# A change to a kernel

A Trainium2 kernel in raw Bass. Each change is traced through the code before it is run; then its result is given, and at the end why.

## The inputs

From the reference program:

~~~python
D_MODEL = 1024
BATCH = 1
SEQ = 256
DEPTH = 1
DEC_BATCH = 8
DEC_SEQ = 1
PAST_LEN = 2048
PAGE_SIZE = 128
HEAD_DIM = 64
D_RWKV = D_MODEL
N_HEADS = D_RWKV // HEAD_DIM
D_DECAY_LORA = 64
D_AAA_LORA = 64
D_GATE_LORA = 128
GN_EPS = 64e-5
D_CONV = D_MODEL
CONV_WIDTH = 31
LN_EPS = 1e-5
N_EXPERTS = 64
N_GROUPS = 8
TOPK_GROUPS = 4
TOP_K = 8
D_EXPERT = 256
D_SHARED = 256
ROUTED_SCALE = 2.5
MOE_BLOCK = 256
RMS_EPS = 1e-6
O_R = 0
O_K = O_R + D_RWKV
O_V = O_K + D_RWKV
O_W = O_V + D_RWKV
O_A = O_W + D_DECAY_LORA
O_G = O_A + D_AAA_LORA
C_RWKV = O_G + D_GATE_LORA
O_GLU = C_RWKV
O_MIX = O_GLU + 2 * D_CONV
C_IN = O_MIX + 2 * D_MODEL
kernel_name = 'rwkv7_conformer_conv_moe_hybrid_step'
~~~

The reference program's inputs, by name, type and shape:

~~~text
x_prompt: float32 [1, 256, 1024]
x_sample: float32 [8, 1, 1024]
state_wkv: float32 [1, 8, 16, 64, 64]
state_shift: float32 [1, 8, 1024]
state_conv: float32 [1, 8, 30, 1024]
norm1_g: float32 [1, 1024]
w_in: float32 [1, 1024, 7424]
mu_shift: float32 [1, 3328]
w0: float32 [1, 1024]
w_decay_up: float32 [1, 64, 1024]
a0: float32 [1, 1024]
a_up: float32 [1, 64, 1024]
g_up: float32 [1, 128, 1024]
k_k: float32 [1, 1024]
k_a: float32 [1, 1024]
r_k: float32 [1, 16, 64]
gn_g: float32 [1, 1024]
gn_b: float32 [1, 1024]
conv_w: float32 [1, 31, 1024]
conv_b: float32 [1, 1024]
cln_g: float32 [1, 1024]
cln_b: float32 [1, 1024]
w_out: float32 [1, 1024, 1024]
norm2_g: float32 [1, 1024]
w_router: float32 [1, 1024, 64]
e_bias: float32 [1, 64]
w_gate: float32 [1, 64, 1024, 256]
w_up: float32 [1, 64, 1024, 256]
w_down: float32 [1, 64, 256, 1024]
ws_gate: float32 [1, 1024, 256]
ws_up: float32 [1, 1024, 256]
ws_down: float32 [1, 256, 1024]
normf_g: float32 [1024]
~~~

## The kernel

This version passes the check below. Parts that the changes do not touch are left out, as marked.

~~~python
import numpy as np
from contextlib import ExitStack
import concourse.bass as bass
from concourse import mybir
F32 = mybir.dt.float32
U32 = mybir.dt.uint32
I32 = mybir.dt.int32
ALU = mybir.AluOpType
ACT = mybir.ActivationFunctionType
AX = mybir.AxisListType
D = 1024
NP = 256
NS = 8
NT = NP + NS
NCOL = NP + 2 * NS
KT = D // 128
NG = 4
CH = 64
NCH = NP // CH
NU = 2 * NCH
CW = 31
QD = D // 4
# ... lines 23 to 30 stand in the diff
UNIT_OF = [u for u in range(NU_E) for _ in range(FIRST_OF[u], FIRST_OF[u + 1])]
LIGHT = [UNITS[UNIT_OF[n]] == 'T' and n > FIRST_OF[UNIT_OF[n]] for n in range(NE)]
RANK = [n if n < NSTATIC else NSTATIC + sum(LIGHT[NSTATIC:n]) if LIGHT[n]
        else NSTATIC + NLIGHT + sum(not x for x in LIGHT[NSTATIC:n]) for n in range(NE)]
assert sorted(RANK) == list(range(NE))
MAXPASS = (NT + STRIP + SLOTS - 1) // SLOTS
NOROW = 16384
GN_EPS, LN_EPS, RMS_EPS = 64e-5, 1e-5, 1e-6
EXP_M05 = float(np.exp(-0.5))
LEVELS = (2, 4, 8, 16, 32)
C_R, C_K, C_V, C_LORA = 0, D, 2 * D, 3 * D
C_GLU_A = 3 * D + 256
C_GLU_B = C_GLU_A + D
C_MIX_A = C_GLU_A + 2 * D
C_MIX_B = C_MIX_A + D
GROUP_SECTIONS = (C_R, C_K, C_V, C_GLU_B, C_GLU_A, C_MIX_A, C_MIX_B)
NSEC = len(GROUP_SECTIONS)
NZ = 2 * NSEC
RKV_DONE = [[0], [1], [2, 3], [4, 5]]
VECS = ('mu_shift', 'w0', 'a0', 'k_k', 'k_a', 'r_k', 'gn_g', 'gn_b', 'conv_b', 'cln_g', 'cln_b')
VROWS = {'mu_shift': 26}
VOFF, _n = {}, 0
for _v in VECS:
    VOFF[_v] = _n
    _n += VROWS.get(_v, KT)
NVEC = _n
def constants():
    p = np.arange(128)
    t = p % 64
    parts = {}
    parts['ident'] = np.eye(128)
    parts['rms_eps'] = np.full((128, 1), RMS_EPS)
    parts['ones'] = np.ones((128, 128))
    s = np.arange(64)
    parts['before'] = p[:, None] < p[None, :]
    parts['slot'] = np.tile(np.arange(SLOTS * MAXPASS)[None, :], (128, 1))
    parts['token'] = p[:, None] + 128 * np.arange(3)[None, :] - NOROW
    tok = p[:, None] + 128 * np.arange(3)[None, :]
    parts['row_valid'] = tok < NT
    parts['row_pad'] = tok >= NT
    parts['gn_eps'] = np.full((128, 1), GN_EPS)
    parts['ln_eps'] = np.full((128, 1), LN_EPS)
    parts['rank_of'] = np.tile(np.array(RANK)[None, :], (128, 1))
    parts['light'] = np.tile(STRIP * np.array(LIGHT)[None, :], (128, 1))
    parts['count_row'] = np.tile(NE * (s[None, :] >= NSTATIC), (128, 1))
    parts['count_col'] = NE * (t[:, None] >= NSTATIC)
    parts['expert_col'] = t[:, None]
    n_late = len(parts)
    parts['same_head'] = (p[:, None] // 64 == p[None, :] // 64)
    parts['eye_st'] = (t[:, None] == s[None, :])
    parts['upper'] = np.concatenate([t[:, None] < s[None, :], t[:, None] <= s[None, :]], 1)
    low1 = (t[:, None] // 2 == s[None, :] // 2) & (t[:, None] % 2 == 1) & (s[None, :] % 2 == 0)
    up1 = (t[:, None] // 2 == s[None, :] // 2) & (t[:, None] % 2 == 0) & (s[None, :] % 2 == 1)
    parts['pair_low'], parts['pair_up'] = low1, up1
    for m in LEVELS:
        parts[f'level{m}'] = ((t[:, None] // (2 * m) == s[None, :] // (2 * m))
                              & (t[:, None] // m % 2 == 1) & (s[None, :] // m % 2 == 0))
    off, cols = {}, 0
    for k, v in parts.items():
        off[k] = (cols, cols + v.shape[1])
        cols += v.shape[1]
    return np.concatenate([np.asarray(v, np.float32) for v in parts.values()], 1), off, off[list(parts)[n_late]][0]
CONST_ARRAY, CONST_OFF, NKEEP = constants()
NCONST = CONST_ARRAY.shape[1]
def layer_step(nc, A, out, stop=9):
    ctx = ExitStack()
    with ctx:
        def sb(name, shape, dt=F32):
            return ctx.enter_context(nc.sbuf_tensor(name, shape, dt))
        def sem(name):
            return ctx.enter_context(nc.semaphore(name))
        class Arena:
            def __init__(self, base, start, end):
                self.base, self.at, self.end = base, start, end
            def take(self, *dims):
                n = int(np.prod(dims))
                ap = self.base[:, self.at:self.at + n]
                self.at += n
                assert self.at <= self.end, (self.at, self.end)
                names = 'abcd'[:len(dims)]
# ... lines 111 to 115 left out
        big = sb("big", [128, TOTAL])
# ... lines 117 to 119 left out
        xrow = keep.take(3, D)
        grow = keep.take(D)
        stat = keep.take(16)
# ... lines 123 to 131 left out
        F = Arena(big, front0, TOTAL)
# ... lines 133 to 168 left out
        TP = F.take(3, NP)
# ... lines 170 to 205 left out
        names = """
          small_in x_in vec_in late_in wout_in hx_in sst_in qv_in os_in dve_chain act_chain xn_ready
# ... lines 208 to 214 left out
        S = {n: sem(n) for n in names}
# ... lines 216 to 224 left out
            def link(ins, name):
                note(ins, name)
                eng.wait_ge(S[name], cnt[name])
            return note, link
        def settle(eng):
            eng.sem_inc(S['passed'], 1)
        def wait(eng, name, k):
            if k > 0:
                eng.wait_ge(S[name], k)
        def z_kind(n):
            if n == 0:
                return 'dve'
            if n == 1:
                return 'dve'
            i = (n - 2) % NZ
            return 'act' if i in (6, 7) or i >= 10 else 'dve'
        def z_wait_free(eng, n):
            if n >= 2:
                kind = z_kind(n - 2)
                eng.wait_ge(S[f'z_free_{kind}'], sum(z_kind(m) == kind for m in range(n - 1)))
        vcol = lambda name, j: VC[:, VOFF[name] + j:VOFF[name] + j + 1]
        mucol = lambda i: VC[:, VOFF['mu_shift'] + i:VOFF['mu_shift'] + i + 1]
        w_in = A['w_in'][0].rearrange("(k p) c -> p k c", p=128)
        halves = ((0, 64), (64, 128))
        PASS = NE * SLOTS
        xg = nc.dram_tensor("xg", (NT, D), F32).ap()
        yrows = nc.dram_tensor("yrows", ((MAXPASS - 1) * PASS, D), F32).ap()
        NSLOT = 5
        SHARED_SLOT = 3
        NXE, NYE, NIX, NGT = 2, 2, 8, 6
        ring0 = TOTAL - NSLOT * 3 * 2048
        assert P2.at <= ring0, (P2.at, ring0)
        E = Arena(big, moe0, ring0)
        x2p = E.take(3, D)
        x2T = E.take(KT, NT)
        hs0 = E.at
        hsh = E.take(2, NT)
        sgs = E.take(2, NT)
        shs = big[:, hs0:hs0 + D]
        scm = E.take(9 * NE)
        sc, rp, MK = (scm[:, 3 * NE * i:3 * NE * i + 3 * NE].rearrange("p (t e) -> p t e", t=3) for i in range(3))
        PGT = scm[:, 0:NT]
        bi, bm = (E.take(3, NE) for _ in range(2))
        keyr, below = bi[:, 0, :], bi[:, 1, :]
        m8 = E.take(24, 8)
        gs, gm, gpen = (E.take(3, 8) for _ in range(3))
        m8b = E.take(3, 8)
        den = E.take(3)
        PG, PGP = (E.take(3, 2, NE) for _ in range(2))
        posm, gate = PG[:, :, 0, :], PG[:, :, 1, :]
        posp, gatep = PGP[:, :, 0, :], PGP[:, :, 1, :]
        perm = E.take(2, NE)
        keyc, rank, ccol = (E.take(1) for _ in range(3))
        ids = E.take(NE).bitcast(I32)
        cntr = E.take(NE)
        cntf, cnti = E.take(1), E.take(1).bitcast(I32)
        OH = [E.take(3, 2 * SLOTS) for _ in range(2)]
        OHg = E.take(3, 2 * SLOTS)
        code = m8.rearrange("p a b -> p (a b)").rearrange("p (t e) -> p t e", t=3)
        code8, gate8 = E.take(3, 8), E.take(3, 8)
        rowf = E.take(3, 8)
        gate8l = E.take(3, 8)
        rowl = E.take(3, 8).bitcast(U32)
        xeT = [E.take(KT, 2 * SLOTS) for _ in range(2)]
        hid = [E.take(FE) for _ in range(2)]
        hT = [E.take(2, 2 * SLOTS) for _ in range(2)]
        idxu = E.take(NIX).bitcast(U32)
        xe = [x2p[:, i, :] for i in range(NXE)]
        ye = [x2p[:, 2, :], E.take(D)]
        xq = E.take(QD)
        wsd = E.take(2, D)
        GT = [x2T.rearrange("p k n -> p (k n)")[:, NT * i:NT * i + NT] for i in range(NGT)]
        E8 = xeT[1].rearrange("p k n -> p (k n)")[:, 0:8 * NE].rearrange("p (a e) -> p a e", a=8)
        comb_q = ps[0][:, 128:128 + QD]
        slot_w = []
        for i in range(NSLOT):
            W_ = Arena(big, ring0 + i * 6144, ring0 + (i + 1) * 6144)
            slot_w.append((W_.take(2, KT, FE), W_.take(2, D)))
        back = big[:, ring0:ring0 + 24 * D].rearrange("p (t j d) -> p t j d", t=3, j=8)
        ps_gt = ps[0][:, 128:512]
        ps_idx, ps_x, ps_gu, ps_ht, ps_y = ps[0], (ps[1], ps[2]), (ps[3], ps[4]), ps[5], (ps[6], ps[7])
        ps_rt, ps_pos, ps_pgt, ps_perm = ps[0], ps[1], ps[2], ps[3]
        ps_sh, ps_sd = (ps[4], ps[5], ps[6], ps[7]), ps[5][:, 256:512]
        xe1, ye1, oh1 = xe[0], ye[0], OH[0][:, :, 0:SLOTS]
        xeT1 = xeT[0].rearrange("p k n -> p (k n)")[:, 0:KT * SLOTS].rearrange("p (k n) -> p k n", k=KT)
        hid1 = hid[0][:, 0:2 * SLOTS]
        hT1 = hT[0].rearrange("p j n -> p (j n)")[:, 0:2 * SLOTS].rearrange("p (j n) -> p j n", j=2)
        for n in """wgu_in wd_in""".split():
            for i in range(NSLOT):
                S[f'{n}{i}'] = sem(f'{n}{i}')
        for i in range(NXE):
            S[f'gath{i}'] = sem(f'gath{i}')
        for n in """
          idx_mm idx_ready xtr_mm x2_out ov_gath passed ov_out code_ready sum_ready ov_sum og_ready g_mm g_ready cb_mm cb_sum back_in ov_pe ov_act ov_dve
          sc_ready2 grow_in wr_in wsd_in h2_ready h2std_ready x2_ready x2t_mm x2t_ready rt_mm sc_ready
          mk_ready pos_mm cnt_ready shg_mm shs_ready shh_ready shd_mm shy_ready oh_ready xet_ready h_mm
          rows_out sig_ready hid_ready htr_mm ht_ready yx_mm ye_act ov_w fin_std fin_ready fin_out rout_ready
          pgt_mm pgt_ready perm_ready perm_mm perm_out
        """.split():
            S[n] = sem(n)
        def load_item(sp, part, slot, src):
            if part < 2:
                dst, ap = slot_w[slot][0][:, part], src.rearrange("(p k) f -> p k f", k=KT)
            else:
                dst, ap = slot_w[slot][1], src.rearrange("(p j) d -> p j d", j=2)
            sp.dma_start(dst, ap).then_inc(S[('wgu_in', 'wgu_in', 'wd_in')[part] + str(slot)], 16)
        def expert_w(part, e):
            name = ('w_gate', 'w_up', 'w_down')[part]
            if isinstance(e, int):
                return A[name][0, e]
            return A[name][0, bass.ds(e, 1)].rearrange("a r c -> (a r) c")
        TAIL = (0, 2, 1)
        LAST = NU_E - 1
        def members(u):
            return range(FIRST_OF[u], FIRST_OF[u + 1])
        def strips(u):
            n = FIRST_OF[u]
            if UNITS[u] == 'P':
                return ((0, SLOTS, n), (SLOTS, SLOTS, n + 1))
            return ((0, STRIP, n), (STRIP, STRIP, n), (2 * STRIP, STRIP, n + 1), (3 * STRIP, STRIP, n + 2))
        def filled(n):
            return n // NSLOT + 1 + (n % NSLOT == SHARED_SLOT)
        def filled_down(n):
            return n // NSLOT + 1
        DOWN_AT, NDOWN = 4, 9
        COMB = ((2, 0), (0, 0), (0, 1), (1, 0), (1, 1))
        NC = len(COMB)
        def comb_bank(q, n):
            return ps[(0, 1, 2, 3, 5)[n] if q == LAST else (0, 1, 2, 1, 2)[n]][:, :]
        def moe_sp(sp):
            for part, n in enumerate(('ws_gate', 'ws_up')):
                load_item(sp, part, SHARED_SLOT, A[n][0])
            for e in range(3):
                for part in range(3):
                    load_item(sp, part, e, expert_w(part, e))
            load_item(sp, 2, 3, expert_w(2, 3))
            sp.wait_ge(S['h2_ready'], 8)
            load_item(sp, 0, 4, expert_w(0, 4))
            sp.wait_ge(S['x2_ready'], 3)
            sp.dma_start(grow, A['normf_g'].rearrange("(a d) -> a d", a=1).partition_broadcast(128)) \
              .then_inc(S['grow_in'], 16)
            sp.dma_start(xg[0:NP, :].rearrange("(t p) d -> p t d", p=128), x2p[:, 0:2, :]).then_inc(S['x2_out'], 16)
            sp.dma_start(xg[NP:NT, :], x2p[0:NS, 2, :]).then_inc(S['x2_out'], 16)
            load_item(sp, 1, 4, expert_w(1, 4))
            sp.dma_start(wsd, A['ws_down'][0].rearrange("(j p) d -> p j d", p=128)).then_inc(S['wsd_in'], 16)
            sp.wait_ge(S['mk_ready'], 1)
            load_item(sp, 2, 4, expert_w(2, 4))
            sp.wait_ge(S['shg_mm'], 4)
            load_item(sp, 0, 3, expert_w(0, 3))
            load_item(sp, 1, 3, expert_w(1, 3))
            sp.wait_ge(S['perm_out'], 1)
            which = {}
            for u in range(NU_E):
                after = [n for n in members(u) if n + NSLOT < NE]
                for n in after:
                    m = n + NSLOT
                    which[m] = m if m < NSTATIC else sp.value_load(ids[0:1, m:m + 1], min_val=0, max_val=NE - 1)
                if after:
                    sp.wait_ge(S['h_mm'], u + 1)
                for n in after:
                    load_item(sp, 0, n % NSLOT, expert_w(0, which[n + NSLOT]))
                    load_item(sp, 1, n % NSLOT, expert_w(1, which[n + NSLOT]))
                behind = [n for n in members(u - 1) if n + NSLOT < NE] if u else []
                if behind:
                    sp.wait_ge(S['yx_mm'], u)
                for n in behind:
                    load_item(sp, 2, n % NSLOT, expert_w(2, which.pop(n + NSLOT)))
            sp.wait_ge(S['cnt_ready'], 1)
            count = sp.value_load(cnti[0:1, 0:1])
            with sp.If(count > SLOTS):
                for c in range(1, MAXPASS):
                    with sp.If(count > SLOTS * c):
                        if c == 1:
                            sp.wait_ge(S['yx_mm'], NU_E)
# ... lines 399 to 413 left out
            for n, t in enumerate(TAIL):
                sp.wait_ge(S['fin_ready'], n + 1)
                dst = out['y_p'][0, 128 * t:128 * t + 128, :] if t < 2 else out['y_s'][:, 0, :]
                sp.dma_start(dst, xrow[0:tile_rows(t), t, :]).then_inc(S['fin_out'], 16)
# ... lines 418 to 420 left out
        def moe_pe(pe, note, mm):
            def turn_raw(t):
                r = tile_rows(t)
                pe.wait_ge(S['h2_ready'], (2, 8, 6)[t])
                for k in range(KT):
                    ins = nc.tensor.transpose(B[2 * t + k // 4][:, 128 * (k % 4):128 * (k % 4) + r],
                                              xrow[0:r, t, k:D:KT], ident[0:r, 0:r])
                    if k % 4 == 3:
                        note(ins, 'x2t_mm')
            def turn_tokens(t):
                r = tile_rows(t)
                pe.wait_ge(S['x2_ready'], 1 + (0, 2, 1)[t])
                for k in range(KT):
                    ins = nc.tensor.transpose(B[2 * t + k // 4][:, 128 * (k % 4):128 * (k % 4) + r],
                                              x2p[0:r, t, 128 * k:128 * k + 128], ident[0:r, 0:r])
# ... lines 436 to 495 left out
            def index(q):
# ... lines 497 to 500 left out
                note(lists(2 * SLOTS, q % NIX, OH[q % 2]), 'idx_mm')
# ... lines 502 to 516 left out
            def turn(q):
                pe.wait_ge(S[f'gath{q % NXE}'], 16 * (q // NXE + 1))
                wait(pe, 'cb_sum', NC * (q - 2))
                for h in range(2):
                    wait(pe, 'xet_ready', 2 * q - 1 + h)
                    for k in range(4 * h, 4 * h + 4):
                        ins = nc.tensor.transpose(ps_x[h][:, 128 * (k % 4):128 * (k % 4) + 128],
                                                  xe[q % NXE][:, 128 * k:128 * k + 128], ident)
# ... lines 525 to 570 left out
            def turn_gates(q):
# ... lines 572 to 574 left out
                pe.wait_ge(S['idx_ready'], min(q + 4, NU_E))
# ... lines 576 to 579 left out
            def combine(q):
                pe.wait_ge(S['g_ready'], min(q + 2, NU_E))
                pe.wait_ge(S['idx_ready'], min(q + 6, NU_E))
                pe.wait_ge(S['ye_act'], 2 * q + 2)
                pe.wait_ge(S['xet_ready'], 2 * min(q + 3, NU_E))
                for n, (t, h) in enumerate(COMB):
                    r = tile_rows(t)
                    i = NC * q
                    if t == 2:
                        wait(pe, 'cb_sum', i - NC + 1)
                        for k in range(4):
                            ins = mm(comb_q[32 * k:32 * k + NS, :], GT[q % NGT][:, NP:NT],
                                     ye[q % NYE][:, QD * k:QD * k + QD])
                    else:
                        wait(pe, 'cb_sum', i if q == LAST else i + n - 1 if n > 2 else i - 2 + n)
                        ins = mm(comb_bank(q, n), GT[q % NGT][:, 128 * t:128 * t + r],
                                 ye[q % NYE][:, 512 * h:512 * h + 512])
                    note(ins, 'cb_mm')
            for q in range(NU_E):
                if q + 3 < NU_E:
# ... lines 600 to 615 left out
                if q + 1 < NU_E:
# ... lines 617 to 622 left out
            with pe.If(count > SLOTS):
                for c in range(1, MAXPASS):
                    with pe.If(count > SLOTS * c):
                        if c == 1:
                            pe.wait_ge(S['ye_act'], 2 * NU_E)
                        with pe.Fori(0, NE) as e:
                            n = (c - 1) * NE + e + 1
                            pe.wait_ge(S['ov_dve'], 5 * n - 4)
                            lists(SLOTS, 0, oh1).then_inc(S['ov_pe'], 1)
                            pe.wait_ge(S['ov_gath'], 16 * n)
                            settle(pe)
                            for k in range(KT):
                                ins = nc.tensor.transpose(ps_x[0][:, SLOTS * k:SLOTS * k + SLOTS],
                                                          xe1[0:SLOTS, 128 * k:128 * k + 128], ident[0:SLOTS, 0:SLOTS])
# ... lines 637 to 656 left out
        def moe_act(act, note, link, fn):
            def squares(t):
                r = tile_rows(t)
                act.wait_ge(S['h2_ready'], (2, 8, 6)[t])
                link(fn(x2p[0:r, t, :], xrow[0:r, t, :], ACT.Square, accum_out=stat[0:r, 9 + t:10 + t]), 'act_chain')
                note(fn(stat[0:r, 12 + t:13 + t], stat[0:r, 9 + t:10 + t], ACT.Sqrt, scale=1.0 / D,
# ... lines 663 to 673 left out
            turned_tokens(1, 2)
            turned_tokens(2, 1)
            act.wait_ge(S['rt_mm'], 1)
            act.wait_ge(S['sc_ready'], 1)
            act.wait_ge(S['x2_ready'], 3)
            for t in range(3):
                r = tile_rows(t)
                note(fn(sc[0:r, t, :], ps_rt[0:r, 64 * t:64 * t + 64], ACT.Sigmoid, scale=stat[0:r, 6 + t:7 + t]),
                     'sc_ready2')
            for n, t in enumerate(TAIL):
                turned_tokens(3 + n, t)
            act.wait_ge(S['shg_mm'], 1)
            note(fn(sgs[:, 0, :], ps_sh[0][:, 0:NT], ACT.Sigmoid), 'shs_ready')
            act.wait_ge(S['pgt_mm'], 1)
            note(fn(PGT, ps_pgt[:, 0:NT], ACT.Copy), 'pgt_ready')
            act.wait_ge(S['shg_mm'], 3)
            note(fn(sgs[:, 1, :], ps_sh[1][:, 0:NT], ACT.Sigmoid), 'shs_ready')
            def turned(q):
                for h in range(2):
                    act.wait_ge(S['xtr_mm'], 2 * q + h + 1)
                    if h == 0:
                        wait(act, 'h_mm', q - 1)
                    note(fn(xeT[q % 2][:, 4 * h:4 * h + 4, :].rearrange("p k n -> p (k n)"), ps_x[h][:, :], ACT.Copy),
                         'xet_ready')
            def sigma(q):
                act.wait_ge(S['h_mm'], q + 1)
                wait(act, 'htr_mm', q - 1)
                note(fn(hid[q % 2], ps_gu[q % 2][:, 0:FE], ACT.Sigmoid), 'sig_ready')
            def hidden_turned(q):
                act.wait_ge(S['htr_mm'], q + 1)
                wait(act, 'yx_mm', q - 1)
                note(fn(hT[q % 2].rearrange("p j n -> p (j n)"), ps_ht[:, 0:FE], ACT.Copy), 'ht_ready')
            def store(q):
                act.wait_ge(S['yx_mm'], q + 1)
                if q >= NYE:
                    act.wait_ge(S['cb_mm'], NC * (q - NYE + 1))
                if q == 0:
                    act.wait_ge(S['x2_out'], 32)
                for h in range(2):
                    note(fn(ye[q % NYE][:, 512 * h:512 * h + 512], ps_y[h][:, :], ACT.Copy), 'ye_act')
            turned(0)
            for q in range(NU_E):
                if q == DOWN_AT + NDOWN - 1:
                    act.wait_ge(S['shd_mm'], NDOWN)
                    for i in range(4):
                        note(fn(shs[0:NS, QD * i:QD * i + QD], ps_sd[32 * i:32 * i + NS, :], ACT.Copy), 'shs_ready')
                if q:
                    hidden_turned(q - 1)
                if q == LAST:
                    store(q - 1)
                sigma(q)
                if q == 4:
                    act.wait_ge(S['cnt_ready'], 1)
                    count = act.value_load(cnti[0:1, 0:1])
                if q + 1 < NU_E:
                    turned(q + 1)
                if 0 < q < LAST:
                    store(q - 1)
            hidden_turned(LAST)
            store(LAST)
            with act.If(count > SLOTS):
                for c in range(1, MAXPASS):
                    with act.If(count > SLOTS * c):
                        with act.Fori(0, NE) as e:
                            n = (c - 1) * NE + e + 1
                            act.wait_ge(S['ov_pe'], 4 * n - 2)
                            fn(xeT1.rearrange("p k n -> p (k n)"), ps_x[0][:, 0:KT * SLOTS], ACT.Copy) \
                                .then_inc(S['ov_act'], 1)
                            act.wait_ge(S['ov_pe'], 4 * n - 1)
                            fn(hid1, ps_gu[0][:, 0:2 * SLOTS], ACT.Sigmoid).then_inc(S['ov_act'], 1)
                            act.wait_ge(S['ov_pe'], 4 * n)
                            fn(ye1[0:SLOTS, 0:512], ps_y[0][0:SLOTS, :], ACT.Copy).then_inc(S['ov_act'], 1)
                            act.wait_ge(S['ov_act'], 3 * n)
                            act.wait_ge(S['ov_dve'], 5 * n)
                            act.dma_start(yrows[bass.ds(e * SLOTS + PASS * (c - 1), SLOTS), :], ye1[0:SLOTS, :]) \
                                .then_inc(S['ov_out'], 16)
                            act.wait_ge(S['ov_out'], 16 * n)
            act.wait_ge(S['cb_sum'], NC * LAST + 1)
            for k in range(4):
                note(fn(shs[0:NS, QD * k:QD * k + QD], xq[32 * k:32 * k + NS, :], ACT.Copy), 'shs_ready')
            for n, t in enumerate(TAIL):
                r = tile_rows(t)
                act.wait_ge(S['sum_ready'], n + 1)
                link(fn(x2p[0:r, t, :], xrow[0:r, t, :], ACT.Square, accum_out=stat[0:r, t:t + 1]), 'act_chain')
                note(fn(stat[0:r, 3 + t:4 + t], stat[0:r, t:t + 1], ACT.Sqrt, scale=1.0 / D,
                        bias=K['rms_eps'][0:r, :]), 'fin_std')
        def moe_dve(dve, note, link, v):
            M, AD = ALU.mult, ALU.add
            chain = 'dve_chain'
            dve.wait_ge(S['hx_in'], 16 * 6)
            dve.wait_ge(S['shift_out'], 32)
            dve.wait_ge(S['grow_in'], 16)
            def residual(t):
                dve.wait_ge(S['wo_mm'], TAIL.index(t) + 1)
                if t < 2:
                    for h in range(2):
                        note(v.tensor_tensor(xrow[:, t, 512 * h:512 * h + 512], B[2 * t + h][:, :],
                                             hrow_x[:, t, 512 * h:512 * h + 512], AD), 'h2_ready')
                else:
                    for i in range(4):
                        at = slice(32 * i, 32 * i + NS)
                        note(v.tensor_tensor(xrow[0:NS, 2, QD * i:QD * i + QD], B[4][at, 0:QD], hq_x[at, :], AD),
                             'h2_ready')
            def normed(t):
                r = tile_rows(t)
                dve.wait_ge(S['h2std_ready'], (1, 3, 2)[t])
                link(v.reciprocal(stat[0:r, 6 + t:7 + t], stat[0:r, 12 + t:13 + t]), chain)
                link(v.scalar_tensor_tensor(
                    out=x2p[0:r, t, :].rearrange("q (k p) -> q p k", k=KT),
                    in0=xrow[0:r, t, :].rearrange("q (p k) -> q p k", k=KT), scalar=stat[0:r, 6 + t:7 + t],
                    in1=grow[0:r, :].rearrange("q (p k) -> q p k", k=KT), op0=M, op1=M), 'x2_ready')
            dve.wait_ge(S['wr_in'], 48)
            link(v.tensor_tensor(wr, wr, gcol.unsqueeze(2).broadcast_to([128, KT, NE]), M), chain)
            residual(0)
            normed(0)
            residual(2)
            residual(1)
            normed(2)
            normed(1)
            v.memset(PGP, 1e6)
            v.memset(perm, 0.0)
            note(v.memset(sc, 0.0), 'sc_ready')
            dve.wait_ge(S['sc_ready2'], 3)
            link(v.tensor_tensor(bi, sc, ebias.unsqueeze(1).broadcast_to([128, 3, NE]), AD), chain)
            for t in range(3):
                for q in range(8):
                    ins = v.max(out=m8[:, 8 * t + q, :], in_=bi[:, t, 8 * q:8 * q + 8])
            link(ins, chain)
            link(v.tensor_tensor(gs.rearrange("p t g -> p (t g)"), m8[:, :, 0], m8[:, :, 1], AD), chain)
            for t in range(3):
                ins = v.max(out=m8b[:, t, :], in_=gs[:, t, :])
            link(ins, chain)
            link(v.memset(m8b[:, :, 4:8], -3e38), chain)
            for t in range(3):
                ins = v.match_replace(out=gm[:, t, :], in_to_replace=m8b[:, t, :], in_values=gs[:, t, :],
                                      imm_value=-3e38)
            link(ins, chain)
            link(v.tensor_scalar(gpen, gm, -2e38, -1e30, ALU.is_ge, M), chain)
            by_group = lambda x: x.rearrange("p t (g c) -> p t g c", g=8)
            link(v.tensor_tensor(by_group(bm), by_group(bi), gpen.unsqueeze(3).broadcast_to([128, 3, 8, 8]), AD), chain)
            for t in range(3):
                link(v.max(out=m8b[:, t, :], in_=bm[:, t, :]), chain)
                link(v.match_replace(out=rp[:, t, :], in_to_replace=m8b[:, t, :], in_values=bm[:, t, :],
                                     imm_value=-3e38), chain)
            link(v.tensor_scalar(MK, rp, -2e38, None, ALU.is_lt), chain)
            link(v.tensor_tensor(MK, MK, K['row_valid'].unsqueeze(2).broadcast_to([128, 3, NE]), M), 'mk_ready')
            link(v.tensor_tensor(rp, sc, MK, M), chain)
            link(v.tensor_reduce(den, rp, AX.X, AD), chain)
            link(v.tensor_tensor(den, den, K['row_pad'], AD), chain)
            link(v.reciprocal(den, den), chain)
            link(v.tensor_scalar(den, den, 2.5, None, M), chain)
            link(v.tensor_tensor(gate, rp, den.unsqueeze(2).broadcast_to([128, 3, NE]), M), chain)
            link(v.tensor_scalar(bm, MK, -1e6, 1e6, M, AD), chain)
            dve.wait_ge(S['pos_mm'], 1)
            link(v.tensor_tensor(posm, bm, ps_pos[:, 0:192].rearrange("p (t e) -> p t e", t=3), AD),
                 'rout_ready')
            def choice(q):
                return PG if q < NSTATIC // 2 else PGP
            def slots_of(q, what):
                n = FIRST_OF[q]
                if UNITS[q] == 'P':
                    return [(0, 2 * SLOTS, SLOTS, 0, choice(q)[:, :, what, n:n + 2])]
                return [(0, SLOTS, SLOTS, 0, choice(q)[:, :, what, n:n + 1]),
                        (SLOTS, 2 * SLOTS, STRIP, STRIP, choice(q)[:, :, what, n + 1:n + 3])]
            def match(dst, q):
                for a, b, w, first, at in slots_of(q, 0):
                    x = (b - a) // w
# ... lines 841 to 851 left out
            def onehot(q):
                wait(dve, 'idx_mm', q - 1)
                note(match(OH[q % 2], q), 'oh_ready')
# ... lines 855 to 866 left out
            def shared_rows(n):
                t, i = divmod(n, 4)
                wait(dve, 'cb_sum', sums[0])
                if t < 2:
                    dve.wait_ge(S['shd_mm'], n + 1)
                    x = xrow[:, t, QD * i:QD * i + QD]
                    note(v.tensor_tensor(x, x, ps_sd, AD), 'shy_ready')
                else:
                    dve.wait_ge(S['shs_ready'], 6)
                    note(v.tensor_tensor(xrow[0:NS, 2, :], xrow[0:NS, 2, :], shs[0:NS, :], AD), 'shy_ready')
# ... lines 877 to 907 left out
            def pair(q):
                if q + 3 < NU_E:
                    fetch_rows(q + 3)
                if q + 4 < NU_E:
# ... lines 912 to 928 left out
            def add_late(q):
                wait(dve, 'shy_ready', sums[1])
                for n, (t, h) in enumerate(COMB):
# ... lines 932 to 936 left out
                        note(v.tensor_tensor(xq[0:96 + NS, :], xq[0:96 + NS, :], comb_q[0:96 + NS, :], AD), 'cb_sum')
                        continue
                    x = xrow[:, t, 512 * h:512 * h + 512]
                    note(v.tensor_tensor(x, x, comb_bank(q, n), AD), 'cb_sum')
                    if q == LAST and h == 1:
                        dve.wait_ge(S['cb_sum'], i + 1)
                        note(v.memset(den[:, 0:1], 0.0), 'sum_ready')
                        if t == 0:
                            dve.wait_ge(S['shs_ready'], 10)
                            x = xrow[0:NS, 2, :]
                            link(v.tensor_tensor(x, x, shs[0:NS, :], AD), 'sum_ready')
# ... lines 948 to 977 left out
            for q in range(1, NU_E):
# ... lines 979 to 982 left out
            with dve.If(count > SLOTS):
                for c in range(1, MAXPASS):
                    with dve.If(count > SLOTS * c):
                        if c == 1:
                            dve.wait_ge(S['ye_act'], 2 * NU_E)
                            for b in range(NXE):
                                dve.wait_ge(S[f'gath{b}'], 16 * len(range(b, NU_E, NXE)))
                            rows_and_gates()
                        with dve.Fori(0, NE) as e:
                            n = (c - 1) * NE + e + 1
                            v.tensor_tensor(oh1, K['slot'][:, SLOTS * c:SLOTS * c + SLOTS].unsqueeze(1)
# ... lines 994 to 1005 left out
                            v.tensor_copy(ye1[0:SLOTS, 512:1024], ps_y[1][0:SLOTS, :]).then_inc(S['ov_dve'], 1)
                            dve.wait_ge(S['ov_out'], 16 * n)
                dve.wait_ge(S['back_in'], 16 * 24)
                for t in TAIL:
                    r = tile_rows(t)
                    for j in range(8):
                        link(v.scalar_tensor_tensor(out=xrow[0:r, t, :], in0=back[0:r, t, j, :],
                                                    scalar=gate8l[0:r, t, j:j + 1], in1=xrow[0:r, t, :], op0=M, op1=AD),
# ... lines 1014 to 1016 left out
            for n, t in enumerate(TAIL):
                r = tile_rows(t)
                dve.wait_ge(S['fin_std'], n + 1)
                link(v.reciprocal(stat[0:r, 6 + t:7 + t], stat[0:r, 3 + t:4 + t]), chain)
                note(v.scalar_tensor_tensor(out=xrow[0:r, t, :], in0=xrow[0:r, t, :], scalar=stat[0:r, 6 + t:7 + t],
                                            in1=grow[0:r, :], op0=M, op1=M), 'fin_ready')
        def moe_pool(pool, link, gp):
# ... lines 1024 to 1032 left out
            for i in range(NU_E):
                pool.wait_ge(S['idx_ready'], i + 1)
                wait(pool, 'xtr_mm', 2 * (i - NXE + 1))
                fetch(2 * SLOTS, xe[i % NXE], i % NIX, f'gath{i % NXE}')
# ... lines 1037 to 1039 left out
            with pool.If(count > SLOTS):
                for c in range(1, MAXPASS):
                    with pool.If(count > SLOTS * c):
                        with pool.Fori(0, NE) as e:
# ... lines 1044 to 1046 left out
                            fetch(SLOTS, xe1, 0, 'ov_gath')
# ... lines 1048 to 1061 left out
        def _(sp):
# ... lines 1063 to 1065 left out
            sp.dma_start(xrow[:, 0, :], x_rows[:, 0, :]).then_inc(S['x_in'], 16)
            sp.dma_start(grow, A['norm1_g'][0:1, :].partition_broadcast(128)).then_inc(S['small_in'], 16)
            sp.dma_start(xrow[0:NS, 2, :], A['x_sample'][:, 0, :]).then_inc(S['small_in'], 16)
            sp.dma_start(shiftrows[0:NS, :], A['state_shift'][0]).then_inc(S['small_in'], 16)
            sp.dma_start(xrow[:, 1, :], x_rows[:, 1, :]).then_inc(S['hx_in'], 16)
# ... lines 1071 to 1160 left out
        def _(pe):
# ... lines 1162 to 1168 left out
            for t in range(2):
                pe.wait_ge(S['xn_ready'], t + 1)
                for k in range(KT):
                    ins = nc.tensor.transpose(B[2 * t + k // 4][:, 128 * (k % 4):128 * (k % 4) + 128],
                                              xrow[:, t, 128 * k:128 * k + 128], ident)
# ... lines 1174 to 1177 left out
            for k in range(KT):
                nc.tensor.transpose(B[4][:, 16 * k:16 * k + 8], xrow[0:NS, 2, 128 * k:128 * k + 128],
# ... lines 1180 to 1416 left out
        def _(act):
            note, link = counted(act)
            def fn(out_, in_, f, **kw):
                return nc.scalar.activation(out_, in_, f, **kw)
            act.wait_ge(S['zero_ready'], 1)
            fn(stat[:, 15:16], PP[:, 0, 0, 0:1], ACT.Sqrt)
            act.wait_ge(S['x_in'], 32)
            for t in range(3):
# ... lines 1425 to 1429 left out
                link(fn(junk[0:rows, :], xrow[0:rows, t, :], ACT.Square, accum_out=stat[0:rows, t:t + 1]), 'act_chain')
                note(fn(stat[0:rows, 3 + t:4 + t], stat[0:rows, t:t + 1], ACT.Sqrt,
# ... lines 1432 to 1461 left out
            def conv_squares(g):
                act.wait_ge(S['c_ready'], g + 1)
                act.wait_ge(S['tapm'], (2 * CW - 1) * (g + 1))
                note(fn(CS[:, 2 * g:2 * g + 2, :], C[:, 2 * g:2 * g + 2, :], ACT.Square), 'csq_ready')
# ... lines 1466 to 1470 left out
            for g in range(NG):
# ... lines 1472 to 1553 left out
                note(fn(SQ, O, ACT.Square), 'gsq_ready')
# ... lines 1555 to 1575 left out
        def _(dve):
# ... lines 1577 to 1585 left out
            for t in range(3):
                rows = 128 if t < 2 else NS
                dve.wait_ge(S['xstd_ready'], t + 1)
                link(v.reciprocal(stat[0:rows, 6 + t:7 + t], stat[0:rows, 3 + t:4 + t]), chain)
                link(v.scalar_tensor_tensor(out=xrow[0:rows, t, :], in0=xrow[0:rows, t, :],
                                            scalar=stat[0:rows, 6 + t:7 + t], in1=grow[0:rows, :],
# ... lines 1592 to 1825 left out
        def _(pool):
# ... lines 1827 to 1829 left out
            pool.dma_start(out['shift_p'][0], xrow[127:128, 1, :]).then_inc(S['shift_out'], 16)
            pool.dma_start(out['shift_s'][0], xrow[0:NS, 2, :]).then_inc(S['shift_out'], 16)
# ... lines 1832 to 1835 left out
            def taps(g, w0, w1, behind=None):
                acc = C[:, 2 * g + 1, 0:NP]
                done = (2 * CW - 1) * g
                def product(w):
# ... lines 1840 to 1842 left out
                    else:
                        if w > 3:
                            pool.wait_ge(S['tapm'], done + 2 * w - 4)
                        note(gp.tensor_scalar(TP[:, w % 3, :], u, cw, None, ALU.mult), 'tapm')
# ... lines 1847 to 1852 left out
                for w in range(w0, w1):
# ... lines 1854 to 1856 left out
                    note(gp.tensor_tensor(acc, acc, TP[:, w % 3, :], ALU.add), 'tapm')
# ... lines 1858 to 1887 left out
~~~

## The check

Each version is built for the chip and then run in the instruction-level simulator with its race detector on. The run must end, and the outputs must be finite and agree with the reference within bounds. A version can fail by a data race, a semaphore race, a deadlock, NaN or inf, wrong values, a read of memory that it has not written, or a refusal by the build. The simulator fills memory that was never written with NaN and refuses most reads of bytes that still belong to an earlier tile.

## Change 1, to the kernel above

~~~diff
--- before.py
+++ after.py
@@ -23,8 +23,8 @@
 NE, FE = 64, 256
 SLOTS = 64
 STRIP = 32
-NSTATIC, NLIGHT = 6, 24
-UNITS = 'PPP' + 'T' + 'TP' * 11
+NSTATIC, NLIGHT = 6, 28
+UNITS = 'PPP' + 'TTP' * 6 + 'TP' * 2
 NU_E = len(UNITS)
 FIRST_OF = [sum(3 if k == 'T' else 2 for k in UNITS[:u]) for u in range(NU_E + 1)]
 assert FIRST_OF[-1] == NE and UNITS.count('T') * 2 == NLIGHT
~~~

### Trace

1. Diff, one hunk. `NLIGHT` goes 24 → 28. `UNITS` goes from `'PPP' + 'T' + 'TP' * 11` to `'PPP' + 'TTP' * 6 + 'TP' * 2`. Touched through derivation, among others: `NU_E`, `FIRST_OF`, `LIGHT`, `RANK`, `LAST`, and ring indices of the last unit such as those of `xe`, `ye`, `OH`, `ps_gu`, `idxu`, `GT`.

2. Counts. Before: 14 P and 12 T, 28+36 = 64 members, `NU_E` = 26, `LAST` = 25. After: 11 P and 14 T, 22+42 = 64, `NU_E` = 25, `LAST` = 24. Both terms of `assert FIRST_OF[-1] == NE and UNITS.count('T') * 2 == NLIGHT` hold (14·2 = 28). `RANK` gives 0–5 static, 6–33 light and 34–63 for the other 30, which is a permutation. Units 0–2 still hold members 0–5, so `q < NSTATIC // 2` in `choice` still fits.

3. Can the weight ring deadlock on TT? Units 3 and 4 hold members 6–8 and 9–11. Unit 4 needs gate/up of 9, 10, 11, replacing members 4, 5, 6; member 6 belongs to unit 3 and is refilled after `sp.wait_ge(S['h_mm'], u + 1)` with u = 3. The down part of 11 waits for `yx_mm` 4, that is, unit 3's down product. Unit 4's own down product is not needed for either. The old string also contained PPPTTP, so at most six `which` entries live at once there too. The ending P holds members 62, 63 in slots 2, 3. No cycle shows in the printed lines.

4. Do light experts above 32 rows lose rows? `parts['light']` is built as `STRIP * LIGHT`, and a T unit matches light slots from `first` = STRIP, so with that offset added to a light expert's positions its first 32 rows, at 32–63, are served and those from 64 on belong to `count > SLOTS`. `MAXPASS` = 359 // 64 = 5 is unchanged. The count's formula is left out; whether the data takes that branch cannot be told.

5. Parity of the last unit is now even. Bank question: `comb_bank(LAST, 3)` is `ps[3]`, which is now also `ps_gu[0]` of unit 24. `combine` first waits `ye_act` at 2·24+2 = 50; `store(24)` follows `yx_mm` 25, which needs the turned hidden rows, made after unit 24's gate/up values were consumed. ACT's own reads in `sigma` precede `store` on its strict FIFO. That bank is closed by the `ye_act` wait, up to the omitted hidden-product lines.

6. Overflow reuse: `OH[0]`, `xe[0]` and `idxu` slot 24 % 8 = 0 now belong to the last unit. DVE waits `ye_act` 50 and `gath0` at 16·13 before overflow work. Closed for these three.

7. Tail reuse of `x2p`. `ye = [x2p[:, 2, :], E.take(D)]`, so unit 24 stores into `ye[0]` = `x2p[:, 2, :]`. Old unit 25 used the separate `ye[1]`. Who writes `x2p[:, 2, :]` afterwards? ACT's tail: `link(fn(x2p[0:r, t, :], xrow[0:r, t, :], ACT.Square, ...)` with `TAIL = (0, 2, 1)`; its second trip writes `x2p[0:8, 2, :]` after `sum_ready` 2.

8. When is `sum_ready` 2 reached? In `add_late(24)`, n = 2 is (0, 1): DVE adds, raises `sum_ready` to 1, waits `shs_ready` 10, then adds the sample rows and raises `sum_ready` to 2. Only after that does it reach n = 3 and n = 4, the two halves of t = 1. `shs_ready` 10 comes from ACT's copies behind `cb_sum` 121, the first add.

9. PE side: n = 3 and n = 4 execute `mm(comb_bank(q, n), GT[...], ye[q % NYE][:, 512 * h:512 * h + 512])`, reading all 128 partitions of `ye[0]`, rows 0–7 included. Their wait for the last unit is `cb_sum` 120, already met. Does ACT wait on them? Its tail waits up to that write are `cb_sum` 121, `sum_ready` 1 and 2 and its own chain; none requires `cb_mm` 124 or 125. The omitted DVE wait lines of `add_late` could only matter by requiring those counts early; the per-bank adds and per-bank `cb_mm` notes give no sign of it. TensorE and ScalarE are ordered only through semaphores, per the Trainium skill's architecture page, so this is a write after an unordered read.

10. Does the overflow branch hide it? If taken, ACT waits `ov_pe`, raised by PE matmuls, and the read is then ordered only if those are queued behind the combine. Without overflow no such wait runs. The first tail trip writes `x2p[:, 0, :]` = `xe[0]`, last read by `turn(24)`, long before the store; that one is harmless.

11. Weighing: counts, ring and banks hold. The odd unit count moves the last expert outputs into `x2p[:, 2, :]`, which ACT's Square for t = 2 overwrites while the last two combine products may still read it. A data race is forecast; the remaining doubt is the overflow branch and the omitted wait in `add_late`.

Verdict before the run: it fails with a data race (chance of passing: 19 in 100).

### Result

The version failed with a data race.

~~~text
RaceCondition: Single-core race (core 0)
WRITE(big) without proper synchronization with prior op READ(big) which is PE instruction #4175, but this WRITE is only synchronized with PE instructions through #4174.
Prior Instruction I-7149 :  PE Matmult wait:S[cb_sum]>=120 out=[dt.float32@bank3_set:[[512, 128], [1, 512]]] in=[dt.float32@big_set+7070:[[53200, 128], [1, 512]], dt.float32@big_set+8222:[[53200, 128], [1, 128]]] start_tensor_calc=True stop_tensor_calc=True tile_size=(128, 128) tile_position=(0, 0)  update:S[cb_mm]++1
Current Instruction I-8240 : ACT Activation wait:S[sum_ready]>=2 out=[dt.float32@big_set+7070:[[53200, 8], [1, 1024]], dt.float32@big_set+5008:[[53200, 8], [1, 1]]] in=[dt.float32@big_set+2958:[[53200, 8], [1, 1024]], 0, 1, 0] func=ActivationFunctionType.Square  update:S[act_chain]++1
~~~

## Trying a fix

Steps 7 to 9 found it: PE #4175 reads `ye[0]` at 7070 into bank 3, `comb_bank(LAST, 3)`; ACT's Square writes eight of those rows, knowing only #4174. The new `UNITS` makes `LAST` even. A repair must make that Square wait for every `cb_mm`, `NC * NU_E` = 125.

~~~diff
--- before.py
+++ after.py
@@ -755,4 +755,6 @@
                 r = tile_rows(t)
                 act.wait_ge(S['sum_ready'], n + 1)
+                if t == 2:
+                    act.wait_ge(S['cb_mm'], NC * NU_E)
                 link(fn(x2p[0:r, t, :], xrow[0:r, t, :], ACT.Square, accum_out=stat[0:r, t:t + 1]), 'act_chain')
                 note(fn(stat[0:r, 3 + t:4 + t], stat[0:r, t:t + 1], ACT.Sqrt, scale=1.0 / D,
~~~

Each of the 25 units notes `cb_mm` five times, so 125 covers both t = 1 products that read `ye[0]`. Neither product waits on ACT's tail, so no cycle arises. The other tail writes go to `xe[0]` and `xe[1]`, whose transposes ACT has already waited for. The number #4175 in the message also means that the overflow branch did not run. Left-out tail lines and the unverified output values are the remaining risk; a pass is expected. Chance of passing: 90 in 100.

The patched version passed the check.

The run confirms the cause and the forecast; the patched version was not run on a chip. The patch cures the fault: 125 covers both last readers of `ye[0]`. It gives up the overlap of the t = 2 Square with those products; the new unit plan stays. The cause's "must make that Square wait" is too strong, since a free destination would also remove the conflict. The try's sentence on the other tail writes holds for the other two Squares only: ACT's tail also writes `shs` and `stat`, which the try did not name.

## Why change 1 failed

Deciding rule, from the Trainium skill's architecture page: engines order only through semaphores, and unsynchronised access to the same memory is a real hazard. Before the change the last unit stored into `ye[1]`, a separate `E.take(D)`, and unit 24's products from `ye[0]` had been combined before unit 25's sums. With the change, a chip could combine squared values in place of the last unit's outputs; the failing version was not run on a chip.

The trace in hindsight. The forecast was right. Steps 7 to 9 decided it and hold. Recounted: 11·2 + 14·3 = 64, `NU_E` = 25, 5·24 + 1 = 121, 5·25 = 125, `ye_act` 50.

Step 9 left the omitted `add_late` lines open; the failing run settles that they do not order the flagged write after the product. Step 10's doubt is settled too: the overflow branch was not taken, since #4175 is the last but one of the 4,176 matmuls and transposes that PE issues without it. The patched version's pass therefore does not test the overflow lines. Step 5 leaned on omitted hidden-product lines, and step 4 on the unprinted count formula.

To carry over. When a change alters the count of units that rotate through a ring of buffers, find which buffers the last units now use, and check that each later write to an alias of one is ordered after every read of the bytes that it overwrites.
